# A change to a kernel

A Trainium2 kernel in raw Bass. Each change is traced through the code before it is run; then its result is given, and at the end why.

## The inputs

From the reference program:

~~~python
D_MODEL = 1024
BATCH = 1
SEQ = 1024
DEPTH = 1
GRID_W = 64
D_MIX = D_MODEL
D_ATTN = D_MIX // 2
D_FOUR = D_MIX - D_ATTN
N_HEADS_A = 8
HEAD_DIM = D_ATTN // N_HEADS_A
WIN_H = 8
WIN_W = 16
N_FOUR_GROUPS = 8
FOUR_GROUP_DIM = D_FOUR // N_FOUR_GROUPS
D_PROJ = 3 * D_ATTN + D_FOUR
N_EXPERT_GROUPS = 4
EXPERTS_PER_GROUP = 8
N_EXPERTS = N_EXPERT_GROUPS * EXPERTS_PER_GROUP
TOP_K_FINE = 2
D_EXPERT = D_MODEL // 4
RMS_EPS = 1e-6
kernel_name = "hymba_natten_fnet_hiermoe_encoder"
_drawn_inputs = setup_inputs
def setup_inputs(seed: int = 0) -> dict:
    key = jax.random.key(seed)
    ks = jax.random.split(key, 18)
    f32 = jnp.float32
    nrm = lambda k, shape, s: jax.random.normal(k, shape, f32) * s
    gain = lambda k, shape: 1.0 + 0.05 * jax.random.normal(k, shape, f32)
    return {
        "x": jax.random.normal(ks[0], (BATCH, SEQ, D_MODEL), f32),
        "norm_mix": gain(ks[1], (DEPTH, D_MODEL)),
        "w_in": nrm(ks[2], (DEPTH, D_MODEL, D_PROJ), D_MODEL ** -0.5),
        "rpb": nrm(ks[3], (DEPTH, N_HEADS_A, 2 * WIN_H - 1, 2 * WIN_W - 1), 0.5),
        "w_four": nrm(ks[4], (DEPTH, N_FOUR_GROUPS, FOUR_GROUP_DIM, FOUR_GROUP_DIM), FOUR_GROUP_DIM ** -0.5),
        "b_four": nrm(ks[5], (DEPTH, D_FOUR), 0.02),
        "g_attn_out": gain(ks[6], (DEPTH, D_ATTN)),
        "g_four_out": gain(ks[7], (DEPTH, D_FOUR)),
        "w_out": nrm(ks[8], (DEPTH, D_MIX, D_MODEL), D_MIX ** -0.5),
        "norm_moe": gain(ks[9], (DEPTH, D_MODEL)),
        "w_router_coarse": nrm(ks[10], (DEPTH, D_MODEL, N_EXPERT_GROUPS), D_MODEL ** -0.5),
        "b_router_coarse": nrm(ks[11], (DEPTH, N_EXPERT_GROUPS), 0.01),
        "w_router_fine": nrm(ks[12], (DEPTH, D_MODEL, N_EXPERTS), D_MODEL ** -0.5),
        "b_router_fine": nrm(ks[13], (DEPTH, N_EXPERTS), 0.01),
        "w_gate": nrm(ks[14], (DEPTH, N_EXPERTS, D_MODEL, D_EXPERT), D_MODEL ** -0.5),
        "w_up": nrm(ks[15], (DEPTH, N_EXPERTS, D_MODEL, D_EXPERT), D_MODEL ** -0.5),
        "w_down": nrm(ks[16], (DEPTH, N_EXPERTS, D_EXPERT, D_MODEL), D_EXPERT ** -0.5),
        "norm_final": gain(ks[17], (D_MODEL,)),
    }
def setup_inputs(seed=0):
    import zlib
    import numpy as np
    out = dict(_drawn_inputs(seed))
    spreads = {}
    factors = {'b_router_coarse': 13.188, 'b_router_fine': 4.128}
    for name, (base, spread) in spreads.items():
        noise = np.random.default_rng([zlib.crc32(name.encode()), seed]).standard_normal(out[name].shape)
        drawn = base * np.exp(spread * noise) if base else spread * noise
        out[name] = __import__('jax').numpy.asarray(drawn.astype(out[name].dtype))
    for name, factor in factors.items():
        out[name] = (out[name] * factor).astype(out[name].dtype)
    return out
~~~

## The kernel

This version passes the check below. Parts that the changes do not touch are left out, as marked.

~~~python
import concourse.bass as bass
import concourse.mybir as mybir
import numpy as np
from contextlib import ExitStack
P = 128
T, D = 1024, 1024
NT, KD = T // P, D // P
GRID_W, ROWS = 64, 16
HEADS, DH = 8, 64
WIN_H, WIN_W = 8, 16
DM = 512
NC = DM // P
# ... lines 13 to 19 left out
NG, NF = 4, 32
EPG = NF // NG
FE = 256
# ... lines 23 to 28 stand in the diff
RPB_PAD = 160
RPB_N = HEADS * RPB_R * RPB_C
Z0 = (RPB_R // 2 - 4) * RPB_C - 1
# ... lines 32 to 37 left out
def constants():
# ... lines 39 to 55 left out
    small[:, C_IOTA4:C_IOTA4 + NG] = np.arange(NG)
# ... lines 57 to 75 left out
def build(nc, io, out):
    f32, f32r, bf16 = mybir.dt.float32, mybir.dt.float32r, mybir.dt.bfloat16
    i32, u32 = mybir.dt.int32, mybir.dt.uint32
# ... lines 79 to 81 left out
    hn_dram = nc.dram_tensor("hn_rows", (T, D), f32).ap()
# ... lines 83 to 86 left out
    w_gate = io["w_gate"].rearrange("o e (k p) n -> p (o e) k n", p=P)
    w_up = io["w_up"].rearrange("o e (k p) n -> p (o e) k n", p=P)
    w_down = io["w_down"].rearrange("o e (k p) n -> p (o e) k n", p=P)
# ... lines 90 to 95 left out
    def at(name, kb, shape, dtype=f32):
        return nc.alloc_sbuf_tensor_at(name, shape, dtype, offset=BASE + int(kb * 32) * 32)
    def sem(name):
        return ctx.enter_context(nc.semaphore(name))
    with ctx:
# ... lines 101 to 110 left out
        xT_hi = at("xT_hi", 4, [P, KD, T], f32r)
        xT_lo = at("xT_lo", 36, [P, KD, T], f32r)
        x_in = at("x_in", 68, [P, NT, D])
        qT = at("qT", 68, [P, NC, T])
        kT = at("kT", 84, [P, NC, T])
        w_raw = at("w_raw", 100, [P, 2, KD, 256])
        w_hi = at("w_hi", 116, [P, 2, KD, 256], f32r)
        w_lo = at("w_lo", 132, [P, 2, KD, 256], f32r)
# ... lines 119 to 127 left out
        junk_x = at("junk_x", 165, [P, D])
# ... lines 129 to 151 left out
        wo_hi = [at("wo_hi0", 181, [P, KD, 512], f32r), at("wo_hi1", 4, [P, KD, 512], f32r)]
        wo_lo = [at("wo_lo0", 165, [P, KD, 512], f32r), at("wo_lo1", 20, [P, KD, 512], f32r)]
        mT_hi = at("mT_hi", 68, [P, KD, T], f32r)
        mT_lo = at("mT_lo", 100, [P, KD, T], f32r)
        h = at("h", 36, [P, NT, D])
        x_res = at("x_res", 132, [P, 4, 512])
        hn = at("hn", 140, [P, 2, D])
# ... lines 159 to 192 stand in the diff
        act_g = at("act_g", 148, [P, FE])
        hid = at("hid", 149, [P, FE])
        hidT_hi = at("hidT_hi", 150, [P, 2, P], f32r)
        hidT_lo = at("hidT_lo", 151, [P, 2, P], f32r)
# ... lines 197 to 203 stand in the diff
        idx_y = at("idx_y", 195.72, [P, 2, 1], u32)
        zero_i = at("zero_i", 195.75, [P, 1], u32)
# ... lines 206 to 216 stand in the diff
        w_loaded = [sem(f"w_loaded{i}") for i in range(2)]
        init_set, fill_set, rms_mid = (sem(n) for n in ("init_set", "fill_set", "rms_mid"))
        HALVES, ONES, WBD_ZERO, ZEROS, ODD_ZERO, TRI = 1, 2, 3, 4, 5, 7
        cols_tr, cols_set, m_done, m_set = (sem(n) for n in ("cols_tr", "cols_set", "m_done", "m_set"))
        x_sq, x_rs, x_scaled, x_tr, x_hi, x_lo = (sem(n) for n in ("x_sq", "x_rs", "x_scaled", "x_tr", "x_hi", "x_lo"))
        w_gained, w_hi_set, w_lo_set, proj_done, evac_act, evac_dve = (
            sem(n) for n in ("w_gained", "w_hi_set", "w_lo_set", "proj_done", "evac_act", "evac_dve"))
        v_stored = [sem(f"v_stored{i}") for i in range(4)]
        vk_in, rpb_mid, bias_in = (sem(n) for n in ("vk_in", "rpb_mid", "bias_in"))
        f1_done, f1_act, f1_dve, f2_done, f2_tmp, f2_dve, f_mid, f_mid_set, y_squared, y_summed, f_moved, f_rs = (
            sem(n) for n in ("f1_done", "f1_act", "f1_dve", "f2_done", "f2_tmp", "f2_dve", "f_mid", "f_mid_set", "y_squared", "y_summed", "f_moved", "f_rs"))
        bm_set, s_done, s_shift, p_set, p_tr, pT_act, pT_dve, pv_done = (
            sem(n) for n in ("bm_set", "s_done", "s_shift", "p_set", "p_tr", "pT_act", "pT_dve", "pv_done"))
        o_inv, o_normed, o_sq, o_rs, o_scaled, o_tr, oT_set = (
            sem(n) for n in ("o_inv", "o_normed", "o_sq", "o_rs", "o_scaled", "o_tr", "oT_set"))
        wo_loaded = [sem(f"wo_loaded{i}") for i in range(3)]
        wo_gained, wo_hi_set, wo_lo_set, m_hi_set, m_lo_set, wo_done, h_part, h_set = (
            sem(n) for n in ("wo_gained", "wo_hi_set", "wo_lo_set", "m_hi_set", "m_lo_set", "wo_done", "h_part", "h_set"))
        xr_loaded = [sem(f"xr_loaded{i}") for i in range(4)]
        gmoe_in, router_in, filled = (sem(n) for n in ("gmoe_in", "router_in", "filled"))
        h_sq, h_rs, hn_set, h_tr, hT_set, r_done = (sem(n) for n in ("h_sq", "h_rs", "hn_set", "h_tr", "hT_set", "r_done"))
        hn_stored = [sem(f"hn_stored{i}") for i in range(2)]
        rt, c_sub, c_exp, d_sub, d_exp, oh_set, rank_done, slots_set, vals_set, slots_scattered = (
            sem(n) for n in ("rt", "c_sub", "c_exp", "d_sub", "d_exp", "oh_set", "rank_done", "slots_set", "vals_set", "slots_scattered"))
        slots_loaded, xg_zero, most_set, gu_half, amid_done, amid_set = (
            sem(n) for n in ("slots_loaded", "xg_zero", "most_set", "gu_half", "amid_done", "amid_set"))
# ... lines 243 to 250 stand in the diff
        y_out = [sem(f"y_out{i}") for i in range(2)]
        xg_tr, xgT_hi_set, xgT_lo_set, gu_done, silu_set, hid_set, hid_tr, hidT_hi_set, hidT_lo_set, dn_done, y_set = (
            sem(n) for n in ("xg_tr", "xgT_hi_set", "xgT_lo_set", "gu_done", "silu_set", "hid_set", "hid_tr",
                             "hidT_hi_set", "hidT_lo_set", "dn_done", "y_set"))
        yp_loaded = x_loaded
        gfin_in, e_one, e_two, e_sq, e_rs, e_set = (sem(n) for n in ("gfin_in", "e_one", "e_two", "e_sq", "e_rs", "e_set"))
        out_stored = [sem(f"out_stored{i}") for i in range(4)]
# ... lines 258 to 261 left out
        for w, (kind, _) in enumerate(CHUNKS):
# ... lines 263 to 269 left out
        BY_ACT = [g for g, (_, kind, _, half) in enumerate(GROUPS) if kind in "qk" or (kind == "u" and half == 1)]
# ... lines 271 to 275 left out
        def wait_evacuated(eng, g):
            if g in BY_ACT:
                eng.wait_ge(evac_act, BY_ACT.index(g) + 1)
            else:
                eng.wait_ge(evac_dve, BY_DVE.index(g) + 1)
        QT = [(a, b) for a in range(2) for b in range(4)]
        M = len(QT) * HEADS
        def wait_pT(eng, m):
            eng.wait_ge(pT_dve if m % 2 else pT_act, m // 2 + 1)
# ... lines 285 to 289 left out
            return CHUNKS[w][1]
        def slot(p, k, d):
            return (p + d) % 2, k + (p + d) // 2
# ... lines 293 to 307 stand in the diff
            eng.wait_ge(most_set, 1)
            over = eng.value_load(most_i[0:1, 0:1])
            with eng.If(over > CAP):
                if before:
                    before()
                with eng.Fori(1, BLOCKS) as b:
                    expert_pass(eng, step, b)
            with eng.Else():
                eng.nop()
            eng.nop()
        @block.sync
        def _(sp):
            sp.dma_start(small[:], io["c_small"]).then_inc(consts_in, 16)
            sp.dma_start(slot_c[:], io["c_slots"]).then_inc(slotc_in, 16)
            for t in range(NT):
# ... lines 323 to 326 left out
                if t == 0:
                    for k, name in ((0, "norm_mix"), (8, "g_attn_out"), (12, "g_four_out"), (16, "b_four")):
                        src = io[name].rearrange("o (k p) -> (o k) p", p=P)
                        sp.dma_start(rows20[k:k + src.shape[0], :], src).then_inc(consts_in, 16)
            sp.wait_ge(init_set, WBD_ZERO)
            for g in range(FG):
                o = 64 * (g % 2)
                sp.dma_start(w_bd[o:o + 64, g // 2, o:o + 64], io["w_four"][0, g]).then_inc(wbd_in, 16)
            sp.dma_start(dft[:].rearrange("p a b c -> p (a b c)"), io["c_dft"]).then_inc(dft_in, 16)
            sp.dma_start(altrow[:], io["c_alt"]).then_inc(dft_in, 16)
            sp.wait_ge(init_set, ZEROS)
            rp = rpb_dram.ap()
            sp.dma_start(rp[:, RPB_PAD:RPB_PAD + RPB_N], io["rpb"].rearrange("o h a b -> o (h a b)")).then_inc(rpb_mid, 16)
# ... lines 340 to 355 left out
            for g in range(4):
                for j in range(4):
                    for lo_b, hi_b in ((0, 3), (1, 2)):
                        row = (4 * g + j) * GRID_W + COL_BASE[lo_b]
                        gap = COL_BASE[hi_b] - COL_BASE[lo_b]
                        src = bass.AP(v_dram.tensor, row * DM, [[DM, KC], [gap * DM, 2], [1, DM]])
# ... lines 362 to 364 left out
            for i in range(QR):
                src = bass.AP(rpb_dram, RPB_PAD + Z0 - RPB_C * i - (QC - 1), [[1, QC], [1, G_LEN]])
                sp.dma_start(bias_g[QC * i:QC * i + QC, :], src).then_inc(bias_in, 16)
            sp.dma_start(mask[:].rearrange("p a b -> p (a b)"), io["c_mask"]).then_inc(bias_in, 16)
            sp.wait_ge(f_rs, 1)
            def load_wo(i):
                n, c = i // KD, i % KD
# ... lines 372 to 379 left out
            for i in range(KD + 3):
# ... lines 381 to 383 left out
            for i in range(KD + 3, 2 * KD):
                load_xr(i - KD + 1)
                load_wo(i)
            sp.wait_ge(m_lo_set, NT)
            sp.dma_start(g_moe[:], io["norm_moe"].partition_broadcast(P).rearrange("p o n -> p (o n)")).then_inc(gmoe_in, 16)
            sp.dma_start(w_r[:, :, 0:NG], io["w_router_coarse"].rearrange("o (k p) n -> p (o k) n", p=P)).then_inc(router_in, 16)
            sp.dma_start(w_r[:, :, NG:], io["w_router_fine"].rearrange("o (k p) n -> p (o k) n", p=P)).then_inc(router_in, 16)
            sp.dma_start(b_r[:, 0:NG], io["b_router_coarse"].partition_broadcast(P).rearrange("p o n -> p (o n)")).then_inc(router_in, 16)
            sp.dma_start(b_r[:, NG:], io["b_router_fine"].partition_broadcast(P).rearrange("p o n -> p (o n)")).then_inc(router_in, 16)
# ... lines 393 to 395 left out
            for i in range(9, 2 * NT):
                load_xr(i)
                if i == 9:
                    sp.wait_ge(fill_set, 1)
                    sp.dma_start(slot_dram.rearrange("(p a) b -> p (a b)", p=P), fill[:]).then_inc(filled, 16)
                if i >= 12:
                    store_hn(i - 12)
# ... lines 403 to 441 stand in the diff
                sp.wait_ge(slots_scattered, 16 * 2 * NT)
                with sp.Fori(1, BLOCKS) as b:
                    sp.wait_ge(idxx_set, NF * b)
# ... lines 445 to 453 stand in the diff
                sp.wait_ge(y_out[0], 16 * NF // 2)
# ... lines 455 to 460 stand in the diff
            for i in range(4):
                sp.wait_ge(out_stored[i], 32)
            for i in range(2):
                sp.wait_ge(hn_stored[i], 64)
            sp.wait_ge(filled, 16)
        @block.scalar
        def _(act):
            def split_w_hi(w):
# ... lines 469 to 471 left out
                act.activation(w_hi[:, w % 2, :, :], w_raw[:, w % 2, :, :], ACT.Copy).then_inc(w_hi_set, 1)
# ... lines 473 to 481 left out
            for t in range(NT):
                if t + 2 < NT:
                    x_square(t + 2)
                for j in range(2):
                    act.wait_ge(x_tr, 2 * t + j + 1)
                    act.activation(xT_hi[:, 4 * j:4 * j + 4, t * P:(t + 1) * P], x_bank(t, j)[:, :].rearrange("p (k n) -> p k n", n=P),
                                   ACT.Copy).then_inc(x_hi, 1)
# ... lines 489 to 491 left out
            for g, (w, kind, s, half) in enumerate(GROUPS):
                if g in BY_ACT:
# ... lines 494 to 496 left out
                    if kind == "u":
                        if c >= 2:
                            wait_evacuated(act, u_group(c - 2, 0))
                        act.activation(u_top[:, c % 2, :], src, ACT.Copy).then_inc(evac_act, 1)
                    elif kind == "q":
                        dst = qT[:, c, 512 * half:512 * half + 512].rearrange("p (b i w) -> p i b w", b=4, i=QR)[:, :, :, ::-1]
                        act.activation(dst, src.rearrange("p (i b w) -> p i b w", i=QR, b=4), ACT.Copy, scale=-DH ** -0.5).then_inc(evac_act, 1)
                    else:
                        act.activation(kT[:, c, 512 * half:512 * half + 512], src, ACT.Copy).then_inc(evac_act, 1)
# ... lines 506 to 508 left out
                if g == 8:
                    act.wait_ge(m_done, 2)
                    for i in range(2):
                        act.activation(m_chan[:, i, :, :].rearrange("p c n -> p (c n)"), bank[6 + i][:, :], ACT.Copy).then_inc(m_set, 1)
            for i in range(4):
                act.wait_ge(f1_done, i + 1)
                act.activation(a_even[:, i, :], bank[4 + i][:, :], ACT.Copy).then_inc(f1_act, 1)
            act.wait_ge(amid_done, 1)
            act.activation(a_mid[:], bank[0][0:1, :], ACT.Copy).then_inc(amid_set, 1)
# ... lines 518 to 534 left out
            def o_scale(q):
                act.wait_ge(o_rs, q + 1)
                act.wait_ge(o_sq, q + 1)
                act.activation(o_sb[:, q % 2, :], o_sb[:, q % 2, :], ACT.Copy, scale=ss_o[:, q:q + 1]).then_inc(o_scaled, 1)
            def o_place(q):
# ... lines 540 to 542 left out
                act.activation(dst, bank[7][:, :].rearrange("p (c r w) -> p c r w", c=NC, w=QC)[:, :, :, ::-1], ACT.Copy).then_inc(oT_set, 1)
            def split_wo_hi(i):
                n, c = i // KD, i % KD
                act.wait_ge(wo_gained, i + 1)
                act.activation(wo_hi[n][:, c, :], wo_raw[:, i % 3, :], ACT.Copy).then_inc(wo_hi_set, 1)
            def pT_copy(m):
# ... lines 549 to 551 left out
                act.activation(pT[:, m % 2, :], bank[3 + m % 2][:, 0:NK], ACT.Copy).then_inc(pT_act, 1)
            for m in range(M):
# ... lines 554 to 572 left out
                if m >= 14 and m % 6 == 2 and (m - 14) // 6 < KD:
# ... lines 574 to 577 left out
            for t in range(NT):
                for j, src in ((0, oT), (1, yT)):
                    act.wait_ge(oT_set, 8)
                    act.activation(mT_hi[:, 4 * j:4 * j + 4, t * P:(t + 1) * P], src[:, :, t * P:(t + 1) * P], ACT.Copy).then_inc(m_hi_set, 1)
            for i in range(KD, 2 * KD):
                split_wo_hi(i)
            for t in range(NT + 1):
# ... lines 585 to 587 left out
                if t >= 1:
                    u = t - 1
                    act.wait_ge(h_tr, 2 * u + 1)
# ... lines 591 to 618 stand in the diff
                    act.wait_ge(gu_done, n)
# ... lines 620 to 638 stand in the diff
            act.activation(r8[:, 6, :], r8[:, 5, :], ACT.Exp).then_inc(d_exp, 1)
            all_blocks(act, step)
            for t in range(NT):
# ... lines 642 to 644 left out
                act.activation(junk_f[:], fin[:, t % 3, :], ACT.Square, accum_out=ss_e[:, t:t + 1]).then_inc(e_sq, 1)
        @block.vector
        def _(dve):
            def split_w_lo(w):
                dve.wait_ge(w_hi_set, w + 1)
                dve.tensor_tensor(w_lo[:, w % 2, :, :], w_raw[:, w % 2, :, :], w_hi[:, w % 2, :, :].bitcast(f32), ALU.subtract)\
# ... lines 651 to 661 left out
            for t in range(NT + 1):
# ... lines 663 to 667 left out
                if t:
                    u = t - 1
                    for j in range(2):
                        dve.wait_ge(x_hi, 2 * u + j + 1)
                        part = (slice(None), slice(4 * j, 4 * j + 4), slice(u * P, (u + 1) * P))
                        dve.tensor_tensor(xT_lo[part], x_bank(u, j)[:, :].rearrange("p (k n) -> p k n", n=P), xT_hi[part].bitcast(f32),
                                          ALU.subtract).then_inc(x_lo, 1)
            split_w_lo(1)
            for g, (w, kind, s, half) in enumerate(GROUPS):
                if g in BY_DVE:
                    dve.wait_ge(proj_done, g + 1)
                    src = bank[g % 4][:, :]
                    if kind == "u":
# ... lines 681 to 687 left out
                        dve.tensor_tensor(u_odd[:, c, 1:HALF], src[:, 1:HALF], rev, ALU.subtract).then_inc(evac_dve, 1)
# ... lines 689 to 734 left out
            def split_wo_lo(i):
                n, c = i // KD, i % KD
                dve.wait_ge(wo_hi_set, i + 1)
                dve.tensor_tensor(wo_lo[n][:, c, :], wo_raw[:, i % 3, :], wo_hi[n][:, c, :].bitcast(f32), ALU.subtract).then_inc(wo_lo_set, 1)
# ... lines 739 to 783 left out
            for t in range(NT + 1):
# ... lines 785 to 791 left out
                if t:
                    u = t - 1
                    dve.wait_ge(h_tr, 2 * u + 2)
                    if u >= 2:
                        dve.wait_ge(r_done, u - 1)
# ... lines 797 to 809 left out
            dve.wait_ge(r_done, NT)
# ... lines 811 to 813 left out
            link(dve.tensor_reduce(c_max, lg[:, :, 0:NG], AX.X, ALU.max))
            dve.tensor_tensor(c_d[:], lg[:, :, 0:NG], over_last(c_max, NG), ALU.subtract).then_inc(c_sub, 1)
            dve.wait_ge(c_sub, 1)
            link(dve.tensor_scalar(c_eq[:], c_d[:], 0.0, None, ALU.is_equal))
            link(dve.scalar_tensor_tensor(c_cand[:], c_eq[:], -100.0, over_tiles(small[:, C_IOTA4:C_IOTA4 + NG], NG), ALU.mult, ALU.add))
            link(dve.tensor_reduce(gi, c_cand[:], AX.X, ALU.min))
            link(dve.tensor_tensor(f_eq[:], over_tiles(grp, NF), over_last(gi, NF), ALU.is_equal))
            link(dve.tensor_scalar(f_eq[:], f_eq[:], -1.0, BIG, ALU.add, ALU.mult))
            link(dve.tensor_tensor(f_m[:], lg[:, :, NG:], f_eq[:], ALU.add))
# ... lines 823 to 832 left out
            dve.tensor_tensor(dm, m2, m1, ALU.subtract).then_inc(d_sub, 1)
            dve.wait_ge(rank_done, 1)
            ranks = bank[7][:, 0:NT * NF].rearrange("p (t n) -> p t n", n=NF)
            dve.tensor_tensor(pick[:, 0, :, :], ranks, oh1[:], ALU.mult)
            link(dve.tensor_tensor(pick[:, 1, :, :], ranks, oh2[:], ALU.mult))
            link(dve.tensor_reduce(r8[:, 10:12, :].rearrange("p c t -> p (c t)"), pick[:].rearrange("p c t n -> p (c t) n"), AX.X, ALU.add))
            dve.wait_ge(slotc_in, 16)
            for c in range(2):
                dve.tensor_tensor(in_slot[:, c, :, :], slot_c[:, S_SLOT:S_SLOT + P].unsqueeze(1).broadcast_to([P, NT, P]),
                                  over_last(r8[:, 10 + c, :], P), ALU.is_equal).then_inc(in_slot_set, 1)
            row, empty, y_row, wrap = (table[:, i, :] for i in range(4))
# ... lines 844 to 854 left out
            link(dve.tensor_reduce(gsum, c_e[:], AX.X, ALU.add))
# ... lines 856 to 860 left out
            def place_all():
                link(dve.tensor_copy(rank_i[:], ranks))
                link(dve.tensor_single_scalar(rank_i[:], rank_i[:], 7, ALU.arith_shift_right))
                link(dve.tensor_copy(rank_b[:], rank_i[:]))
                link(dve.scalar_tensor_tensor(rank[:], rank_b[:], float(NF * CAP - CAP), ranks, ALU.mult, ALU.add))
                link(dve.tensor_tensor(rank[:], rank[:], over_tiles(small[:, C_SLOT:C_SLOT + NF], NF), ALU.add))
                dve.tensor_tensor(pick[:, 0, :, :], rank[:], oh1[:], ALU.mult)
# ... lines 868 to 876 stand in the diff
                    dve.wait_ge(xgT_hi_set, 2 * n1 + j + 1)
                    dve.tensor_tensor(xgT_lo[:, 4 * j:4 * j + 4, :].rearrange("p k n -> p (k n)"), bank[2 + j][:, :],
                                      xgT_hi[:, 4 * j:4 * j + 4, :].rearrange("p k n -> p (k n)").bitcast(f32), ALU.subtract).then_inc(xgT_lo_set, 1)
            def y_rows_out(n2, p2, k2):
                dve.wait_ge(dn_done, n2 + 1)
# ... lines 882 to 892 stand in the diff
                    dve.wait_ge(silu_set, n)
                    ge(dve, hid_tr, n - 1)
                    dve.tensor_tensor(hid[:], act_g[:], bank[pp][:, FE:2 * FE], ALU.mult).then_inc(hid_set, 1)
                if l is None or l >= 2:
                    y_rows_out(n - 2, p, k - 1)
                if l != 0:
                    dve.wait_ge(hidT_hi_set, n)
# ... lines 900 to 914 stand in the diff
                        dve.wait_ge(e_set, t - 2)
                    dve.wait_ge(yp_loaded[t], 32)
                    dve.scalar_tensor_tensor(fin[:, t % 3, :], y_pair[:, t, 0, :], mix_w[:, 0, t:t + 1], h[:, t, :], ALU.mult, ALU.add).then_inc(e_one, 1)
                    dve.wait_ge(e_one, t + 1)
                    dve.scalar_tensor_tensor(fin[:, t % 3, :], y_pair[:, t, 1, :], mix_w[:, 1, t:t + 1], fin[:, t % 3, :], ALU.mult, ALU.add).then_inc(e_two, 1)
# ... lines 920 to 925 stand in the diff
        @block.gpsimd
        def _(pool):
            rms_count = [0]
# ... lines 929 to 935 left out
            def gain_w(w):
                pool.wait_ge(w_loaded[w % 2], 16 * (w // 2 + 1))
                pool.tensor_tensor(w_raw[:, w % 2, :, :], w_raw[:, w % 2, :, :], g_mix.unsqueeze(2).broadcast_to([P, KD, 256]), ALU.mult)\
# ... lines 939 to 946 left out
            for t in range(NT):
                rms(ss_x[:, t:t + 1], x_sq, t + 1, x_rs, D)
# ... lines 949 to 954 left out
            def gain_wo(i):
                n, c = i // KD, i % KD
# ... lines 957 to 959 left out
            for m in range(M):
# ... lines 961 to 965 left out
                view = bass.AP(bias_g, z, [[G_LEN, P], [RPB_C, KR], [1, KC]])
                pool.tensor_tensor(bm[:, m % 3, :].rearrange("p (r w) -> p r w", w=KC), mask[:, q, :].rearrange("p (r w) -> p r w", w=KC),
                                   view, ALU.subtract).then_inc(bm_set, 1)
# ... lines 969 to 972 left out
                if m >= 12 and m % 6 == 0 and (m - 12) // 6 < KD:
                    gain_wo((m - 12) // 6)
            rms(ss_o[:, 7:8], o_sq, 8, o_rs, DM)
            for i in range(KD, 2 * KD):
# ... lines 977 to 980 left out
            pool.iota(slot_val[:, :, :, 1], pattern=[[P, NT], [T, 2]], base=0, channel_multiplier=1).then_inc(vals_set, 1)
            for t in range(NT):
# ... lines 983 to 989 stand in the diff
            for c, one_hot in enumerate((oh1, oh2)):
                pool.tensor_scalar(sel[:, c, :, 0, :], one_hot[:], slot_c[:, S_ROW:S_ROW + 1], None, ALU.mult).then_inc(sel_set, 1)
                tiles = slot_c[:, S_TILE + c * NT:S_TILE + (c + 1) * NT].unsqueeze(2).broadcast_to([P, NT, NF])
                pool.tensor_tensor(sel[:, c, :, 1, :], one_hot[:], tiles, ALU.mult).then_inc(sel_set, 1)
            def scatter_slots():
                pool.wait_ge(filled, 16)
                pool.wait_ge(slots_set, 1)
                pool.wait_ge(vals_set, 3)
                for t in range(NT):
                    for c in range(2):
                        pool.indirect_dma_start(slot_dram, bass.IndirectOffsetOnAxis(ap=slot_of[:, c, t:t + 1], axis=0), slot_val[:, t, c, :], None)\
                            .then_inc(slots_scattered, 16)
            def gather(e2, n2, p2, k2):
# ... lines 1003 to 1005 left out
                pool.indirect_dma_start(xg[:, p2, :], None, hn_dram, bass.IndirectOffsetOnAxis(ap=idx_x[:, p2, :], axis=0),
                                        bounds_check=T - 1, oob_is_err=False).then_inc(xg_in[p2], 16)
            def scatter(e2, n2, p2, k2):
                pool.wait_ge(y_set, n2 + 1)
                ge(pool, y_out[p2], 16 * k2)
                pool.tensor_tensor(idx_y[:, p2, :], slot_all[:, e2, 1:2], zero_i[:], ALU.add).then_inc(idxy_set, 1)
                pool.wait_ge(idxy_set, n2 + 1)
# ... lines 1013 to 1019 stand in the diff
                        pool.wait_ge(vals_set, 1)
                    else:
                        pool.wait_ge(slots_loaded, n // NF * 16)
                    gather(e, n, p, k)
                    pn, kn = slot(p, k, 1)
                    gather(e + 1, n + 1, pn, kn)
                if l is None or l + 2 < NF:
                    pool.wait_ge(xg_tr, n + 1)
                    gather(e + 2, n + 2, p, k + 1)
                if l is None or l >= 2:
# ... lines 1030 to 1036 stand in the diff
            pool.wait_ge(xg_zero, 1)
            for i in range(2):
                pool.wait_ge(hn_stored[i], 64)
            all_blocks(pool, step, scatter_slots)
            for t in range(NT):
                rms(ss_e[:, t:t + 1], e_sq, t + 1, e_rs, D)
        @block.tensor
        def _(pe):
# ... lines 1045 to 1059 left out
            for g, (w, kind, s, half) in enumerate(GROUPS):
# ... lines 1061 to 1065 left out
                if g == 8:
                    pe.wait_ge(wbd_in, 16 * FG)
                    for i, c in enumerate((C_CC, C_SC)):
# ... lines 1069 to 1074 left out
                for k in range(KD):
                    first, last = k == 0, k == KD - 1
# ... lines 1077 to 1179 left out
            for i in range(2 * NT):
# ... lines 1181 to 1186 left out
                for part in range(2):
                    for k in range(4):
                        c = 4 * part + k
                        if t == 0:
                            pe.wait_ge(wo_lo_set, KD * n + c + 1)
# ... lines 1192 to 1205 left out
                def route(u):
# ... lines 1207 to 1209 left out
                    for k in range(KD):
                        last = pe.matmul(bank[6][:, u * (NG + NF):(u + 1) * (NG + NF)], hT[:, u % 2, k, :], w_r[:, k, :],
                                         start=(k == 0), stop=(k == KD - 1))
                    last.then_inc(r_done, 1)
# ... lines 1214 to 1228 left out
            for c in range(2):
                pe.wait_ge(in_slot_set, c + 1)
                for t in range(NT):
                    last = pe.matmul(bank[6][:, 0:2 * NF], in_slot[:, c, t, :], sel[:, c, t, :, :].rearrange("p a e -> p (a e)"),
                                     start=(c == 0 and t == 0), stop=(c == 1 and t == NT - 1))
            last.then_inc(table_done, 1)
            def x_T(n1, p1, k1):
                pe.wait_ge(xg_in[p1], 16 * (k1 + 1))
                ge(pe, xgT_lo_set, 2 * n1)
                for d in range(KD):
                    last = pe.transpose(bank[2 + d // 4][:, d % 4 * P:(d % 4 + 1) * P], xg[:, p1, d * P:(d + 1) * P], ident)
                last.then_inc(xg_tr, 1)
            def gate_up(n, p, j):
                pe.wait_ge(gu_lo_set, 2 * n + j + 1)
                for k in range(4):
# ... lines 1244 to 1250 stand in the diff
                if more:
                    pe.wait_ge(xgT_lo_set, 2 * n + 2)
                    ge(pe, hid_set, n - 1)
                    gate_up(n, p, 0)
                if l != 0:
                    pe.wait_ge(hid_set, n)
                    ge(pe, hidT_lo_set, n - 1)
                    for c in range(2):
                        last = pe.transpose(bank[4][:, c * P:(c + 1) * P], hid[:, c * P:(c + 1) * P], ident)
                    last.then_inc(hid_tr, 1)
                if more:
                    gate_up(n, p, 1)
                if l is None or l < NF - 1:
                    pn, kn = slot(p, k, 1)
                    x_T(n + 1, pn, kn)
                if l != 0:
                    pe.wait_ge(hidT_lo_set, n)
                    pe.wait_ge(dn_lo_set, n)
                    ge(pe, y_set, n - 1)
                    pp = (p + 1) % 2
                    for c in range(2):
                        for half in range(2):
                            cols_ = slice(512 * half, 512 * half + 512)
                            last = three(pe, bank[5 + half][:, :], hidT_hi[:, c, :], hidT_lo[:, c, :],
                                         dn_hi[:, pp, c, cols_], dn_lo[:, pp, c, cols_], c == 0, c == 1)
                    last.then_inc(dn_done, 1)
            all_blocks(pe, step)
_INPUTS = ("x", "norm_mix", "w_in", "rpb", "w_four", "b_four", "g_attn_out", "g_four_out", "w_out", "norm_moe",
           "w_router_coarse", "b_router_coarse", "w_router_fine", "b_router_fine", "w_gate", "w_up", "w_down", "norm_final")
def kernel(**inputs):
# ... lines 1281 to 1285 left out
    io = {name: nc.dram_tensor(name, a.shape, mybir.dt.float32, kind="ExternalInput").ap() for name, a in arrays.items()}
    out = nc.dram_tensor("out", (1, T, D), mybir.dt.float32, kind="ExternalOutput").ap()
    build(nc, io, out)
    result = run_bass_kernel_spmd(nc, [arrays], core_ids=[0])
    return result.results[0]["out"]
~~~

## The check

Each version is built for the chip and then run in the instruction-level simulator with its race detector on. The run must end, and the outputs must be finite and agree with the reference within bounds. A version can fail by a data race, a semaphore race, a deadlock, NaN or inf, wrong values, a read of memory that it has not written, or a refusal by the build. The simulator fills memory that was never written with NaN and refuses most reads of bytes that still belong to an earlier tile. The race detector takes semaphore waits and drains, with what follows from them, as order. Queue order serves between TensorE's matmuls and transposes, except in the row-tile case below; on another engine it does not order a compute instruction's write after an earlier compute instruction's read, whatever the distance. It also counts as data races, when nothing orders them, two engines on one PSUM bank and 32-partition quadrant, reads included; two matmuls from different row tiles of one tiling mode into one bank and quadrant; and two Pool instructions in which different Q7 cores both read or both write the same 16 partitions, the cores being counted from each operand's start partition. A wait on an engine's compute instruction covers its earlier compute instructions. Most reads of SBUF or PSUM bytes last written under another tensor's name are refused, padding included.

## Change 1, to the kernel above

~~~diff
--- before.py
+++ after.py
@@ -23,6 +23,8 @@
 CAP = P
 BLOCKS = T // CAP
 SLOTS = BLOCKS * NF * CAP
+RING = 3
+USES = [(NF - r + RING - 1) // RING for r in range(RING)]
 SKIP = 1 << 20
 EPS = 1e-6
 BIG = 1e30
@@ -159,34 +161,34 @@
         junk_h = at("junk_h", 148, [P, D])
         g_moe = at("g_moe", 152, [P, D])
         w_r = at("w_r", 156, [P, KD, NG + NF])
-        b_r = at("b_r", 157.2, [P, NG + NF])
+        b_r = at("b_r", 207.6, [P, NG + NF])
         fill = at("fill", 158, [P, 512], u32)
         hT = at("hT", 165, [P, 2, KD, P])
-        lg = at("lg", 173, [P, NT, NG + NF])
-        c_d = at("c_d", 174.2, [P, NT, NG])
-        c_e = at("c_e", 174.4, [P, NT, NG])
-        c_eq = at("c_eq", 174.6, [P, NT, NG])
-        c_cand = at("c_cand", 174.8, [P, NT, NG])
-        r8 = at("r8", 175, [P, 12, NT])
+        lg = at("lg", 191, [P, NT, NG + NF])
+        c_d = at("c_d", 192.2, [P, NT, NG])
+        c_e = at("c_e", 192.4, [P, NT, NG])
+        c_eq = at("c_eq", 192.6, [P, NT, NG])
+        c_cand = at("c_cand", 192.8, [P, NT, NG])
+        r8 = at("r8", 193, [P, 12, NT])
         f_m = at("f_m", 176, [P, NT, NF])
         f_eq = at("f_eq", 177, [P, NT, NF])
         f_cand = at("f_cand", 178, [P, NT, NF])
         oh1 = at("oh1", 197, [P, NT, NF])
         oh2 = at("oh2", 198, [P, NT, NF])
         oh = at("oh", 181, [P, NT, NF], bf16)
-        rank = at("rank", 182, [P, NT, NF])
-        rank_i = at("rank_i", 183, [P, NT, NF], i32)
-        rank_b = at("rank_b", 184, [P, NT, NF])
-        pick = at("pick", 185, [P, 2, NT, NF])
-        sel = at("sel", 160, [P, 2, NT, 2, NF], bf16)
+        rank = at("rank", 150, [P, NT, NF])
+        rank_i = at("rank_i", 196, [P, NT, NF], i32)
+        rank_b = at("rank_b", 151, [P, NT, NF])
+        pick = at("pick", 148, [P, 2, NT, NF])
+        sel = at("sel", 184, [P, 2, NT, 2, NF], bf16)
         in_slot = at("in_slot", 187, [P, 2, NT, P], bf16)
-        table = at("table", 162, [P, 4, NF])
-        gu_raw = at("gu_raw", 68, [P, 2, KD, 2, FE])
-        dn_raw = at("dn_raw", 100, [P, 2, 2, D])
+        table = at("table", 186, [P, 4, NF])
+        gu_raw = [at(f"gu_raw{i}", kb, [P, KD, 2, FE]) for i, kb in enumerate((68, 84, 152))]
+        dn_raw = [at(f"dn_raw{i}", kb, [P, 2, D]) for i, kb in enumerate((100, 108, 199))]
         gu_hi = at("gu_hi", 4, [P, KD, 2 * FE], f32r)
         gu_lo = at("gu_lo", 20, [P, KD, 2 * FE], f32r)
         dn_hi = at("dn_hi", 116, [P, 2, 2, D], f32r)
-        dn_lo = at("dn_lo", 165, [P, 2, 2, D], f32r)
+        dn_lo = at("dn_lo", 168, [P, 2, 2, D], f32r)
         xg = at("xg", 132, [P, 2, D])
         xgT_hi = at("xgT_hi", 140, [P, KD, P], f32r)
         xgT_lo = at("xgT_lo", 144, [P, KD, P], f32r)
@@ -197,7 +199,7 @@
         y_sb = at("y_sb", 187, [P, 2, D])
         slot_all = at("slot_all", 195, [P, NF, 2], u32)
         slot_val = at("slot_val", 195.3, [P, NT, 2, 2], u32)
-        slot_f = at("slot_f", 199, [P, 2, NT])
+        slot_f = at("slot_f", 186.75, [P, 2, NT])
         slot_of = at("slot_of", 195.5, [P, 2, NT], u32)
         mix_w = at("mix_w", 195.6, [P, 2, NT])
         idx_x = at("idx_x", 195.7, [P, 2, 1], u32)
@@ -206,11 +208,11 @@
         most = at("most", 195.8, [P, 2], f32)
         most_i = at("most_i", 195.9, [P, 2], i32)
         y_pair = at("y_pair", 68, [P, NT, 2, D])
-        g_fin = at("g_fin", 152, [P, D])
+        g_fin = at("g_fin", 132, [P, D])
         fin = at("fin", 4, [P, 3, D])
         o_fin = at("o_fin", 16, [P, 4, D])
         junk_f = at("junk_f", 32, [P, D])
-        ss_e = at("ss_e", 156, [P, 8])
+        ss_e = at("ss_e", 136, [P, 8])
         bank = [ctx.enter_context(nc.psum_tensor(f"bank{i}", [P, 512], f32)) for i in range(8)]
         consts_in, wbd_in, dft_in = (sem(n) for n in ("consts_in", "wbd_in", "dft_in"))
         x_loaded = [sem(f"x_loaded{t}") for t in range(NT)]
@@ -243,8 +245,8 @@
         f_ssum, hT_set_act = (sem(n) for n in ("f_ssum", "hT_set_act"))
         slotc_in, sel_set, in_slot_set, table_done, table_set = (
             sem(n) for n in ("slotc_in", "sel_set", "in_slot_set", "table_done", "table_set"))
-        gu_loaded = [sem(f"gu_loaded{i}") for i in range(2)]
-        dn_loaded = [sem(f"dn_loaded{i}") for i in range(2)]
+        gu_loaded = [sem(f"gu_loaded{i}") for i in range(RING)]
+        dn_loaded = [sem(f"dn_loaded{i}") for i in range(RING)]
         gu_hi_set, gu_lo_set, dn_hi_set, dn_lo_set = (sem(n) for n in ("gu_hi_set", "gu_lo_set", "dn_hi_set", "dn_lo_set"))
         idxx_set, idxy_set, idx_seen = sem("idxx_set"), sem("idxy_set"), sem("idx_seen")
         xg_in = [sem(f"xg_in{i}") for i in range(2)]
@@ -293,15 +295,20 @@
         def ge(eng, which, value):
             if not isinstance(value, int) or value > 0:
                 eng.wait_ge(which, value)
+        def ring_at(l, b):
+            return l % RING, USES[l % RING] * b + l // RING
         def expert_pass(eng, step, b):
             def peeled(l):
-                step(l, l, NF * b + l, NF // 2 * b + l // 2, l % 2)
+                step(l, l, NF * b + l, NF // 2 * b + l // 2, l % 2, lambda d: ring_at(l + d, b))
             for l in range(4):
                 peeled(l)
-            with eng.Fori(2, NF // 2 - 1) as i:
-                for p in range(2):
-                    step(None, 2 * i + p, NF * b + 2 * i + p, NF // 2 * b + i, p)
-            for l in (NF - 2, NF - 1, NF):
+            with eng.Fori(0, 4) as i:
+                for u in range(6):
+                    def ring(d):
+                        place, uses = ring_at(4 + u + d, b)
+                        return place, uses + 2 * i
+                    step(None, 6 * i + 4 + u, NF * b + 6 * i + 4 + u, NF // 2 * b + 3 * i + (4 + u) // 2, u % 2, ring)
+            for l in range(28, NF + 1):
                 peeled(l)
         def all_blocks(eng, step, before=None):
             expert_pass(eng, step, 0)
@@ -403,39 +410,30 @@
             for t in range(4, NT):
                 store_hn(t)
             sp.wait_ge(wo_done, 4 * NT)
-            def load_gu(n, e, p, reuse):
-                if reuse:
-                    sp.wait_ge(gu_hi_set, 2 * (n - 1))
-                    sp.wait_ge(gu_lo_set, 2 * (n - 1))
-                sp.dma_start(gu_raw[:, p, :, 0, :], w_gate[:, e, :, :]).then_inc(gu_loaded[p], 16)
-                sp.dma_start(gu_raw[:, p, :, 1, :], w_up[:, e, :, :]).then_inc(gu_loaded[p], 16)
-            def load_dn(n, e, p, reuse):
-                if reuse:
-                    sp.wait_ge(dn_hi_set, n - 1)
-                    sp.wait_ge(dn_lo_set, n - 1)
-                sp.dma_start(dn_raw[:, p, :, :], w_down[:, e, :, :]).then_inc(dn_loaded[p], 16)
-            def one(e):
-                return bass.ds(e, 1)
-            def load_expert(n, e, p, reuse):
-                if isinstance(e, int):
-                    load_gu(n, e, p, reuse)
-                    load_dn(n, e, p, reuse)
-                    return
-                if reuse:
-                    sp.wait_ge(gu_hi_set, 2 * (n - 1))
-                    sp.wait_ge(gu_lo_set, 2 * (n - 1))
-                sp.dma_start(gu_raw[:, p, :, 0, :], w_gate[:, one(e), :, :].rearrange("p o k n -> p (o k) n")).then_inc(gu_loaded[p], 16)
-                sp.dma_start(gu_raw[:, p, :, 1, :], w_up[:, one(e), :, :].rearrange("p o k n -> p (o k) n")).then_inc(gu_loaded[p], 16)
-                if reuse:
-                    sp.wait_ge(dn_hi_set, n - 1)
-                    sp.wait_ge(dn_lo_set, n - 1)
-                sp.dma_start(dn_raw[:, p, :, :], w_down[:, one(e), :, :].rearrange("p o k n -> p (o k) n")).then_inc(dn_loaded[p], 16)
-            load_expert(0, 0, 0, False)
-            load_expert(1, 1, 1, False)
-            sp.dma_start(g_fin[:], io["norm_final"].rearrange("(o n) -> o n", o=1).partition_broadcast(P).rearrange("p o n -> p (o n)")).then_inc(gfin_in, 16)
-            with sp.Fori(1, NF // 2) as i:
-                for p in range(2):
-                    load_expert(2 * i + p, 2 * i + p, p, True)
+            def one(ap, e):
+                return ap[:, bass.ds(e, 1), :, :].rearrange("p o k n -> p (o k) n")
+            def load_expert(e, r, split):
+                if split is not None:
+                    sp.wait_ge(gu_hi_set, 2 * split)
+                    sp.wait_ge(gu_lo_set, 2 * split)
+                sp.dma_start(gu_raw[r][:, :, 0, :], one(w_gate, e)).then_inc(gu_loaded[r], 16)
+                sp.dma_start(gu_raw[r][:, :, 1, :], one(w_up, e)).then_inc(gu_loaded[r], 16)
+                if split is not None:
+                    sp.wait_ge(dn_hi_set, split)
+                    sp.wait_ge(dn_lo_set, split)
+                sp.dma_start(dn_raw[r][:], one(w_down, e)).then_inc(dn_loaded[r], 16)
+            def load_rest(b):
+                with sp.Fori(1, NF // RING) as i:
+                    for r in range(RING):
+                        load_expert(RING * i + r, r, NF * b + RING * i + r - RING + 1)
+                for l in range(NF // RING * RING, NF):
+                    load_expert(l, l % RING, NF * b + l - RING + 1)
+            load_expert(0, 0, None)
+            load_expert(1, 1, None)
+            sp.wait_ge(r_done, NT)
+            sp.wait_ge(filled, 16)
+            load_expert(2, 2, None)
+            load_rest(0)
             sp.wait_ge(most_set, 1)
             over = sp.value_load(most_i[0:1, 0:1])
             with sp.If(over > CAP):
@@ -445,9 +443,9 @@
                     sp.wait_ge(idxy_set, NF * b)
                     sp.dma_start(slot_all[:], slot_dram[bass.ds(b * NF * CAP, NF * CAP), :].rearrange("(e s) b -> s e b", s=CAP))\
                       .then_inc(slots_loaded, 16)
-                    with sp.Fori(0, NF // 2) as i:
-                        for p in range(2):
-                            load_expert(NF * b + 2 * i + p, 2 * i + p, p, True)
+                    for r in range(RING):
+                        load_expert(r, r, NF * b)
+                    load_rest(b)
                 sp.wait_ge(y_out[0], 16 * NF // 2 * BLOCKS)
                 sp.wait_ge(y_out[1], 16 * NF // 2 * BLOCKS)
             with sp.Else():
@@ -455,6 +453,8 @@
                 sp.wait_ge(y_out[1], 16 * NF // 2)
             for t in range(NT):
                 sp.dma_start(y_pair[:, t, :, :], y_rows[:, t, :, :]).then_inc(yp_loaded[t], 16)
+                if t == 1:
+                    sp.dma_start(g_fin[:], io["norm_final"].rearrange("(o n) -> o n", o=1).partition_broadcast(P).rearrange("p o n -> p (o n)")).then_inc(gfin_in, 16)
             for t in range(NT):
                 sp.wait_ge(e_set, t + 1)
                 sp.dma_start(out_rows[:, t, :], o_fin[:, t % 4, :]).then_inc(out_stored[t % 4], 16)
@@ -591,28 +591,28 @@
                     if u >= 2:
                         act.wait_ge(r_done, u - 1)
                     act.activation(hT[:, u % 2, 0:4, :].rearrange("p k n -> p (k n)"), bank[4][:, :], ACT.Copy).then_inc(hT_set_act, 1)
-            def gu_hi_half(n1, p1, k1, j):
-                act.activation(gu_hi[:, 4 * j:4 * j + 4, :], gu_raw[:, p1, 4 * j:4 * j + 4, :, :].rearrange("p k a n -> p k (a n)"),
+            def gu_hi_half(r, j):
+                act.activation(gu_hi[:, 4 * j:4 * j + 4, :], gu_raw[r][:, 4 * j:4 * j + 4, :, :].rearrange("p k a n -> p k (a n)"),
                                ACT.Copy).then_inc(gu_hi_set, 1)
-            def dn_high(n1, p1, k1):
-                act.wait_ge(dn_loaded[p1], 16 * (k1 + 1))
+            def dn_high(n1, p1, r, uses):
+                act.wait_ge(dn_loaded[r], 16 * (uses + 1))
                 ge(act, dn_done, n1 - 1)
-                act.activation(dn_hi[:, p1, :, :], dn_raw[:, p1, :, :], ACT.Copy).then_inc(dn_hi_set, 1)
-            def first_splits(n1, p1, k1):
-                act.wait_ge(gu_loaded[p1], 32 * (k1 + 1))
+                act.activation(dn_hi[:, p1, :, :], dn_raw[r][:], ACT.Copy).then_inc(dn_hi_set, 1)
+            def first_splits(n1, r, uses):
+                act.wait_ge(gu_loaded[r], 32 * (uses + 1))
                 ge(act, gu_done, n1)
-                gu_hi_half(n1, p1, k1, 0)
-                gu_hi_half(n1, p1, k1, 1)
-                dn_high(n1, p1, k1)
+                gu_hi_half(r, 0)
+                gu_hi_half(r, 1)
+                dn_high(n1, 0, r, uses)
             def xgT_high(n1):
                 act.wait_ge(xg_tr, n1 + 1)
                 act.wait_ge(gu_done, n1) if not isinstance(n1, int) or n1 > 0 else None
                 act.activation(xgT_hi[:, 0:4, :].rearrange("p k n -> p (k n)"), bank[2][:, :], ACT.Copy).then_inc(xgT_hi_set, 1)
                 act.activation(xgT_hi[:, 4:8, :].rearrange("p k n -> p (k n)"), bank[3][:, :], ACT.Copy).then_inc(xgT_hi_set, 1)
-            def step(l, e, n, k, p):
+            def step(l, e, n, k, p, ring):
                 if l == 0:
                     if not isinstance(n, int):
-                        first_splits(n, p, k)
+                        first_splits(n, *ring(0))
                     xgT_high(n)
                 if l != 0:
                     pp, kp = slot(p, k, -1)
@@ -620,19 +620,19 @@
                     ge(act, hid_set, n - 1)
                     act.activation(act_g[:], bank[pp][:, 0:FE], ACT.Silu).then_inc(silu_set, 1)
                 if l != 0 and (l is None or l < NF):
-                    dn_high(n, p, k)
+                    dn_high(n, p, *ring(0))
                 if l != 0:
                     act.wait_ge(hid_tr, n)
                     act.activation(hidT_hi[:].rearrange("p k n -> p (k n)"), bank[4][:, 0:2 * P], ACT.Copy).then_inc(hidT_hi_set, 1)
                 if l is None or l < NF - 1:
-                    pn, kn = slot(p, k, 1)
-                    act.wait_ge(gu_loaded[pn], 32 * (kn + 1))
+                    r, uses = ring(1)
+                    act.wait_ge(gu_loaded[r], 32 * (uses + 1))
                     act.wait_ge(gu_half, n + 1)
-                    gu_hi_half(n + 1, pn, kn, 0)
+                    gu_hi_half(r, 0)
                     xgT_high(n + 1)
-                    gu_hi_half(n + 1, pn, kn, 1)
+                    gu_hi_half(r, 1)
             act.wait_ge(wo_done, 4 * NT)
-            first_splits(0, 0, 0)
+            first_splits(0, *ring_at(0, 0))
             act.wait_ge(c_sub, 1)
             act.activation(c_e[:], c_d[:], ACT.Exp).then_inc(c_exp, 1)
             act.wait_ge(d_sub, 1)
@@ -868,9 +868,9 @@
                 link(dve.tensor_tensor(pick[:, 1, :, :], rank[:], oh2[:], ALU.mult))
                 link(dve.tensor_reduce(slot_f[:].rearrange("p c t -> p (c t)"), pick[:].rearrange("p c t n -> p (c t) n"), AX.X, ALU.add))
                 dve.tensor_copy(slot_of[:], slot_f[:]).then_inc(slots_set, 1)
-            def gu_lo_half(p1, j, n1):
+            def gu_lo_half(r, j, n1):
                 dve.wait_ge(gu_hi_set, 2 * n1 + j + 1)
-                dve.tensor_tensor(gu_lo[:, 4 * j:4 * j + 4, :], gu_raw[:, p1, 4 * j:4 * j + 4, :, :].rearrange("p k a n -> p k (a n)"),
+                dve.tensor_tensor(gu_lo[:, 4 * j:4 * j + 4, :], gu_raw[r][:, 4 * j:4 * j + 4, :, :].rearrange("p k a n -> p k (a n)"),
                                   gu_hi[:, 4 * j:4 * j + 4, :].bitcast(f32), ALU.subtract).then_inc(gu_lo_set, 1)
             def xgT_low(n1):
                 for j in range(2):
@@ -882,11 +882,11 @@
                 ge(dve, y_out[p2], 16 * k2)
                 dve.tensor_copy(y_sb[:, p2, 0:512], bank[5][:, :])
                 dve.tensor_copy(y_sb[:, p2, 512:], bank[6][:, :]).then_inc(y_set, 1)
-            def step(l, e, n, k, p):
+            def step(l, e, n, k, p, ring):
                 if l == 0:
                     if not isinstance(n, int):
-                        gu_lo_half(p, 0, n)
-                        gu_lo_half(p, 1, n)
+                        gu_lo_half(ring(0)[0], 0, n)
+                        gu_lo_half(ring(0)[0], 1, n)
                     xgT_low(n)
                 if l != 0:
                     pp, kp = slot(p, k, -1)
@@ -900,15 +900,14 @@
                     dve.tensor_tensor(hidT_lo[:].rearrange("p k n -> p (k n)"), bank[4][:, 0:2 * P],
                                       hidT_hi[:].rearrange("p k n -> p (k n)").bitcast(f32), ALU.subtract).then_inc(hidT_lo_set, 1)
                 if l is None or l < NF - 1:
-                    gu_lo_half(slot(p, k, 1)[0], 0, n + 1)
+                    gu_lo_half(ring(1)[0], 0, n + 1)
                 if l is None or l < NF - 1:
                     xgT_low(n + 1)
-                    gu_lo_half(slot(p, k, 1)[0], 1, n + 1)
+                    gu_lo_half(ring(1)[0], 1, n + 1)
                 if l == NF:
                     pp, kp = slot(p, k, -1)
                     y_rows_out(n - 1, pp, kp)
             all_blocks(dve, step, place_all)
-            dve.wait_ge(gfin_in, 16)
             for t in range(NT + 2):
                 if t < NT:
                     if t >= 3:
@@ -920,6 +919,8 @@
                 if t >= 2:
                     u = t - 2
                     dve.wait_ge(e_rs, u + 1)
+                    if u == 0:
+                        dve.wait_ge(gfin_in, 16)
                     if u >= 4:
                         dve.wait_ge(out_stored[u % 4], 16 * (u // 4))
                     dve.scalar_tensor_tensor(o_fin[:, u % 4, :], fin[:, u % 3, :], ss_e[:, u:u + 1], g_fin[:], ALU.mult, ALU.mult).then_inc(e_set, 1)
@@ -983,7 +984,7 @@
                 rms(ss_h[:, t:t + 1], h_sq, t + 1, h_rs, D)
             for j in range(2):
                 pool.wait_ge(gu_hi_set, j + 1)
-                pool.tensor_tensor(gu_lo[:, 4 * j:4 * j + 4, :], gu_raw[:, 0, 4 * j:4 * j + 4, :, :].rearrange("p k a n -> p k (a n)"),
+                pool.tensor_tensor(gu_lo[:, 4 * j:4 * j + 4, :], gu_raw[0][:, 4 * j:4 * j + 4, :, :].rearrange("p k a n -> p k (a n)"),
                                    gu_hi[:, 4 * j:4 * j + 4, :].bitcast(f32), ALU.subtract).then_inc(gu_lo_set, 1)
             pool.wait_ge(slotc_in, 16)
             pool.wait_ge(oh_set, 1)
@@ -1013,7 +1014,7 @@
                 pool.sem_inc(idx_seen, 1)
                 pool.indirect_dma_start(y_dram, bass.IndirectOffsetOnAxis(ap=idx_y[:, p2, :], axis=0), y_sb[:, p2, :], None,
                                         bounds_check=2 * T - 1, oob_is_err=False).then_inc(y_out[p2], 16)
-            def step(l, e, n, k, p):
+            def step(l, e, n, k, p, ring):
                 if l == 0:
                     if isinstance(n, int):
                         pool.wait_ge(table_set, 2)
@@ -1030,7 +1031,7 @@
                     scatter(e - 2, n - 2, p, k - 1)
                 if l is None or l < NF:
                     pool.wait_ge(dn_hi_set, n + 1)
-                    pool.tensor_tensor(dn_lo[:, p, :, :], dn_raw[:, p, :, :], dn_hi[:, p, :, :].bitcast(f32), ALU.subtract).then_inc(dn_lo_set, 1)
+                    pool.tensor_tensor(dn_lo[:, p, :, :], dn_raw[ring(0)[0]][:], dn_hi[:, p, :, :].bitcast(f32), ALU.subtract).then_inc(dn_lo_set, 1)
                 if l == NF:
                     pp, kp = slot(p, k, -1)
                     scatter(e - 1, n - 1, pp, kp)
@@ -1244,7 +1245,7 @@
                     d = 4 * j + k
                     last = three(pe, bank[p][:, :], xgT_hi[:, d, :], xgT_lo[:, d, :], gu_hi[:, d, :], gu_lo[:, d, :], d == 0, d == KD - 1)
                 last.then_inc(gu_done if j else gu_half, 1)
-            def step(l, e, n, k, p):
+            def step(l, e, n, k, p, ring):
                 if l == 0:
                     x_T(n, p, k)
                 more = l is None or l < NF
~~~

### Trace

1. Inventory, in diff order.
   - `RING = 3` and `USES` are added.
   - Address hunk:
     - `b_r` goes to 207.6, `lg`, the `c_*` tiles and `r8` to 191-193.4, `rank`/`rank_b`/`pick` to 148-152, and `rank_i` to 196.
     - `sel` goes to 184, `table` to 186, `dn_lo` to 168, `slot_f` to 186.75, `g_fin` to 132 and `ss_e` to 136.
     - `gu_raw` becomes three tiles (68, 84, 152) and `dn_raw` three (100, 108, 199).
   - `gu_loaded` and `dn_loaded` have three semaphores each.
   - `expert_pass` is repartitioned and passes `ring`.
   - SP loads are rewritten, with new waits on `r_done` and `filled`; the `g_fin` load moves after `y_pair[1]`.
   - ACT, DVE and Pool splits index by ring; the DVE `gfin_in` wait moves to `u == 0`.

2. Ring arithmetic. `USES` = (34//3, 33//3, 32//3) = [11, 11, 10]. Ring 0 holds experts 0, 3, …, 30 (11), ring 1 holds 1, …, 31 (11), ring 2 holds 2, …, 29 (10). These agree with the per-block offset `USES[l % RING] * b`.

3. Loop coverage. Steps 0 to 3 are peeled; `Fori(0, 4)` with six bodies gives l = 6i+4+u, which is 4..9 first and 22..27 last; then 28..32. `k` = 3i+(4+u)//2: i=1, u=3 is l=13, k=6, p=1, as wanted. `ring(0)` there is `ring_at(7)` = (1, 2) plus 2i = (1, 4), and 13 = 3*4+1. `ring(1)` is (2, 4): expert 14. Is the late-bound closure a danger? `ring` is called inside `step` before `u` changes, so no. At l = 28 and 29 Pool still gathers 30 and 31 because `l + 2 < NF`; at l = 32 every use of `ring` is gated off.

4. SP load waits. Expert l reuses the place of l-3, so splits must have reached l-2 for `dn_*` and 2(l-2) for `gu_*`. `NF * b + RING * i + r - RING + 1` at i=1, r=0 gives 1: expert 0 finished. At i=9, r=2 (l=29) it gives 27: expert 26. The tail l=31 gives 29: expert 28. In block b the first three wait for NF*b, which covers all earlier experts. The loop `Fori(1, 10)` plus 30 and 31 loads everything once.

5. Can two loads in flight meet one wait? `gu_loaded[r]` takes two increments of 16 per use, and the consumer waits `32 * (uses + 1)`. The next use is issued only after both splits, which follow that wait. `dn_loaded[r]` is guarded likewise by `dn_hi_set`. The Trainium skill's rule that only the full 16 of each DMA means landed is respected.

6. Consumers. `first_splits(0, *ring_at(0, 0))` reads place 0; Pool's first `gu_lo` reads `gu_raw[0]`. In a later block `ring(0)` at l=0 is (0, 11b), and `dn_high(n1, 0, …)` uses parity 0 for n=32b, which is right. DVE's `gu_lo_half(ring(1)[0], …, n + 1)` matches ACT's `ring(1)`, and Pool's `dn_raw[ring(0)[0]]` matches ACT's `dn_high(n, p, *ring(0))`.

7. `gu_raw[2]` spans 152-168 (8*2*256*4 = 16 KiB). Under it lie, among others, `g_moe` 152-156, `w_r` from 156, `fill` 158-160, and `hT` 165-173. Could the load of expert 2 land on a live reader? `sp.wait_ge(r_done, NT)` covers PE's reads of `w_r` and `hT`, and through the transposes `hn` and its gain. `sp.wait_ge(filled, 16)` covers the DMA read of `fill`. `b_r`, still read by DVE after `r_done`, has left for 207.6; `sel` and `table` have left 160-163. `dn_raw[2]` 199-207 starts where `oh2` ends (199). Whether a persistent constant such as `slot_c` lies there is in left-out lines.

8. `dn_lo` spans 168-184 and now covers `oh` (181-181.5) and `f_m`, `f_eq`, `f_cand`. Pool first writes it in step 0, after `pool.wait_ge(table_set, 2)`. The table follows `rank_done` and `table_done`, hence PE's read of `oh`. `sel` starts at 184 and ends at 186, `table` ends at 186.5, and `slot_f` is 186.75 to 186.81, below `y_sb` at 187.

9. `lg`, the `c_*` tiles and `r8` now lie under `y_sb[:, 1]` (191-195). With 32-byte rounding, `lg` ends at 192.125 and `c_d` starts at 192.1875; the others are also disjoint. Is DVE's write of `y_sb` ordered after DVE's own reads of these, queue order being insufficient? `y_rows_out` waits `dn_done`, which PE raises after `hid_set`, a later DVE instruction. That wait covers the reads. `wo_hi[0]` (181-197) was read before the router ran.

10. `pick`, `rank`, `rank_b` share 148-152 with `junk_h`, `act_g`, `hid`, `hidT_hi`, `hidT_lo`. First use: DVE writes `pick` after `rank_done`, which follows the last `junk_h` write through `h_sq` and the router. ACT's first Silu into `act_g` waits `gu_done` 1, whose matmuls wait `xgT_lo_set` from DVE after the `pick` reduction. In `place_all`, DVE has just waited `dn_done` 32 at l=32, so PE has finished with `hidT` and `hid`. In block 1, Silu waits `gu_done` 33, again behind DVE's `xgT_lo`; `hidT_hi` waits `hid_tr`, behind `hid_set`. `rank_i` at 196-197 stops at `oh1`, which is still live.

11. Final phase. `g_fin` 132-136 and `ss_e` at 136 lie on `xg`. SP issues `g_fin` after both `y_out` totals in either branch, and every scatter follows PE's reads of `xg` through `y_set`. ACT writes `ss_e` after a `yp_loaded` load, which SP issues behind the same totals. The moved wait precedes the first read, `if u == 0: dve.wait_ge(gfin_in, 16)`. `y_pair` (68-132) falls on raw weights whose splits are already complete.

12. Deadlock? SP's new waits need `r_done`, raised by PE from router and hn work; the router loads are issued earlier on SP, as is the `filled` DMA. Expert 3 needs expert 0's splits; Pool's `dn_lo` needs `table_set`, which needs nothing later from SP.

13. Space and builder. `b_r` ends at 6643*32+144 = 212720 bytes past `BASE`, 272 bytes below 208 KiB. `BASE` is not printed, so this cannot be closed as a total. Two more semaphores join roughly 160, under the 256 on the core, of which some are reserved. The products 11*b and 3*i are ordinary expressions.

14. Weighing. The riskiest new access is the DMA of expert 2 into 152-168 and 199-207; `sp.wait_ge(r_done, NT)` with `sp.wait_ge(filled, 16)` closes the printed occupants. No printed line leads to a failure; residual risk is a hidden constant in the new ranges or the top-of-memory fit. The forecast is a pass.

Verdict before the run: it passes the check (chance of passing: 82 in 100).

### Result

The version passed the check.

## Why change 1 passed

A near version failed with a data race:

~~~text
RaceCondition: Single-core race (core 0)
WRITE(b_r_110) without proper synchronization with prior op READ(wo_hi0_98) which is PE instruction #1782, but this WRITE is only synchronized with PE instructions through #1751. The current op is SDMA packets on HWDGE queue of SP (qSPDynamicHW) engines 0,1,2,3,4,5,6,7,8,9,10,11,12,13,14,15 (#120 on engine 0).
Prior Instruction I-6913 :  PE Matmult out=[dt.float32@bank2_set:[[512, 128], [1, 512]]] in=[dt.float32r@wo_hi0_98_set+1024:[[4096, 128], [1, 512]], dt.float32r@mT_hi_102_set+2944:[[8192, 128], [1, 128]]] start_tensor_calc=False stop_tensor_calc=False tile_size=(128, 128) tile_position=(0, 0) 
[cut]
~~~

From that version to this one:

~~~diff
--- before.py
+++ after.py
@@ -162,5 +162,5 @@
         g_moe = at("g_moe", 152, [P, D])
         w_r = at("w_r", 156, [P, KD, NG + NF])
-        b_r = at("b_r", 186.55, [P, NG + NF])
+        b_r = at("b_r", 207.6, [P, NG + NF])
         fill = at("fill", 158, [P, 512], u32)
         hT = at("hT", 165, [P, 2, KD, P])
~~~

The easiest place to break is the moved `b_r`. SP issues its two bias loads right after `sp.wait_ge(m_lo_set, NT)`, long before `sp.wait_ge(wo_done, 4 * NT)`, so output-projection matmuls can still be reading `wo_hi0`, which spans 181 to 197 KiB.

The near version had `b_r` at 186.55. Rounded down, that is 5969*32 = 191008 bytes, and 144 bytes from there lie inside `wo_hi0`. Its message names the pair exactly: an SP DMA writing `b_r_110`, synchronized with PE only through #1751, against PE #1782 reading `wo_hi0_98`.

`b_r = at("b_r", 207.6, [P, NG + NF])` removes the overlap. It starts at byte 212576, past `dn_raw[2]`, which ends at 207 KiB. In the kernel before the change, 157.2 also lay outside `wo_hi0`, but now `gu_raw[2]` covers 152 to 168. `lg`, `sel` and `table` may reuse `wo_hi0` because they are written behind `r_done`, after the projection on PE.

The rule comes from the message and the check: a DMA write into bytes PE still reads needs a wait that covers that read.

On a chip. No chip run of this version is shown, and a pass in the simulator leaves that open.

The trace in hindsight. The forecast was right. Step 7 decided it for the ring's third place, with `r_done` and `filled`; for `b_r` it saw only that it "has left for 207.6". No step traced what the early bias load could land on.

Step 11 is false in part: `y_pair` (68-132) "falls on raw weights whose splits are already complete". In that range raw weights end at 116; 116-132 is `dn_hi`, read by PE, and the `y_out` totals cover it.

Step 13's "roughly 160" semaphores is an estimate, and `BASE` was unseen; the pass settles that the build fits. It also settles, for the checker, the unseen occupants of 199-207 and of 207.6 that steps 7 and 14 left open.

To carry over. When a tile loaded by DMA is moved, take the waits actually standing before that load and check every earlier reader of the new bytes against them; a later wait that protects neighbouring tiles does not protect an early load.
